# A change to a kernel

A Trainium2 kernel in raw Bass. Each change is traced through the code before it is run; then its result is given, and at the end why.

## The inputs

From the reference program:

~~~python
D_MODEL = 1024
BATCH = 1
SEQ = 1024
DEPTH = 2
DEC_BATCH = 8
DEC_SEQ = 4
PAST_LEN = 2048
PAGE_SIZE = 128
N_MIXERS = 4
GROUP_W = D_MODEL // N_MIXERS
HEAD_DIM = 64
N_HEADS = GROUP_W // HEAD_DIM
CONV_W = 3
DIL_PAIRS = ((128, 1), (512, 4), (2048, 16))
DIL_BLOCK = 128
MAX_WINDOW = 2048
DSA_TOPK = 256
DSA_QBLOCK = 128
IDX_HEADS = 4
IDX_DIM = 32
CHUNK = 128
GMLP_GROUPS = 4
ROPE_THETA = 500000.0
ROPE_FRAC = 4
D_FF = -(-8 * D_MODEL // (3 * 256)) * 256
EPS = 1e-6
SPLIT_SIZES = (GROUP_W,) * 9 + (IDX_HEADS * IDX_DIM, IDX_DIM, IDX_HEADS) + (GROUP_W,) * 2
PROJ_COLS = sum(SPLIT_SIZES)
ATTN_SCALE = HEAD_DIM ** -0.5
kernel_name = "hymba_conv_dilated_dsa_gmlp_step"
_drawn_inputs = setup_inputs
def setup_inputs(seed: int = 0) -> dict:
    key = jax.random.key(seed)
    ks = jax.random.split(key, 24)
    n_pages = PAST_LEN // PAGE_SIZE
    n_pool = (5 * DEC_BATCH * n_pages) // 4
    wb = min(MAX_WINDOW, PAST_LEN)
    def nrm(k, shape, s=1.0):
        return s * jax.random.normal(k, shape, jnp.float32)
    perm = jax.random.permutation(ks[8], n_pool)
    page_table = perm[:DEC_BATCH * n_pages].reshape(DEC_BATCH, n_pages).astype(jnp.int32)
    return {
        "x_prompt": nrm(ks[0], (BATCH, SEQ, D_MODEL)),
        "x_sample": nrm(ks[1], (DEC_BATCH, DEC_SEQ, D_MODEL)),
        "cache_conv_a": nrm(ks[2], (DEPTH, DEC_BATCH, CONV_W - 1, GROUP_W)),
        "cache_k_b": nrm(ks[3], (DEPTH, DEC_BATCH, wb, N_HEADS, HEAD_DIM)),
        "cache_v_b": nrm(ks[4], (DEPTH, DEC_BATCH, wb, N_HEADS, HEAD_DIM)),
        "cache_k_c": nrm(ks[5], (DEPTH, n_pool, PAGE_SIZE, N_HEADS, HEAD_DIM)),
        "cache_v_c": nrm(ks[6], (DEPTH, n_pool, PAGE_SIZE, N_HEADS, HEAD_DIM)),
        "cache_kidx_c": nrm(ks[7], (DEPTH, n_pool, PAGE_SIZE, IDX_DIM)),
        "page_table": page_table,
        "w_in": nrm(ks[9], (DEPTH, D_MODEL, PROJ_COLS), D_MODEL ** -0.5),
        "conv_w_a": nrm(ks[10], (DEPTH, CONV_W, GROUP_W), 0.5),
        "ln_g_d": 1.0 + nrm(ks[11], (DEPTH, GROUP_W), 0.05),
        "ln_b_d": nrm(ks[12], (DEPTH, GROUP_W), 0.02),
        "w_s_d": nrm(ks[13], (DEPTH, GMLP_GROUPS, CHUNK, CHUNK), CHUNK ** -0.5),
        "b_s_d": 1.0 + nrm(ks[14], (DEPTH, GMLP_GROUPS, CHUNK), 0.1),
        "w_o": nrm(ks[15], (DEPTH, D_MODEL, D_MODEL), D_MODEL ** -0.5),
        "w_gate": nrm(ks[16], (DEPTH, D_MODEL, D_FF), D_MODEL ** -0.5),
        "w_up": nrm(ks[17], (DEPTH, D_MODEL, D_FF), D_MODEL ** -0.5),
        "w_down": nrm(ks[18], (DEPTH, D_FF, D_MODEL), D_FF ** -0.5),
        "g_pre_mix": 1.0 + nrm(ks[19], (DEPTH, D_MODEL), 0.05),
        "g_post_mix": 1.0 + nrm(ks[20], (DEPTH, D_MODEL), 0.05),
        "g_pre_ffn": 1.0 + nrm(ks[21], (DEPTH, D_MODEL), 0.05),
        "g_post_ffn": 1.0 + nrm(ks[22], (DEPTH, D_MODEL), 0.05),
    }
def setup_inputs(seed=0):
    import zlib
    import numpy as np
    out = dict(_drawn_inputs(seed))
    spreads = {}
    factors = {'ln_b_d': 2.872}
    for name, (base, spread) in spreads.items():
        noise = np.random.default_rng([zlib.crc32(name.encode()), seed]).standard_normal(out[name].shape)
        drawn = base * np.exp(spread * noise) if base else spread * noise
        out[name] = __import__('jax').numpy.asarray(drawn.astype(out[name].dtype))
    for name, factor in factors.items():
        out[name] = (out[name] * factor).astype(out[name].dtype)
    return out
~~~

## The kernel

This version passes the check below. Parts that the changes do not touch are left out, as marked.

~~~python
from contextlib import ExitStack, contextmanager
import numpy as np
import concourse.bass as bass
from concourse import mybir
ALU = mybir.AluOpType
ACT = mybir.ActivationFunctionType
AX = mybir.AxisListType
F32 = mybir.dt.float32
BF16 = mybir.dt.bfloat16
I32 = mybir.dt.int32
F32R = mybir.dt.float32r
P = 128
D = 1024
DEPTH = 2
SEQ = 1024
DB, DT = 8, 4
PAST = 2048
PAGE = 128
PAGES = PAST // PAGE
POOL_PAGES = 5 * DB * PAGES // 4
GW = 256
NH, HD = 4, 64
IXH, IXD = 4, 32
TOPK = 256
FF = 2816
EPS = 1e-6
SCALE = HD ** -0.5
THETA = 500000.0
NEG = -1e30
TAKEN = -3e38
SQ = PAST // 4
SLOTS = [7, 6, 2, "s", 5, 4, 3]
KC = D // P
FC = FF // P
NS = DB * DT
TILES = SEQ // P + 1
PT = SEQ // P
# ... lines 38 to 46 left out
FAR_TILES = (PAST - 512) // 16 * DT // P
NEAR_TILES = 512 // P
BT = FAR_TILES + NEAR_TILES
CT = PAGES
# ... lines 51 to 59 left out
def constants():
# ... lines 61 to 73 left out
    own = hb[:, None] == b[None, :]
# ... lines 75 to 100 left out
    for name, half in (("rope_h", HD // 8), ("rope_i", IXD // 8)):
        inv = np.float32(THETA) ** (-np.arange(half, dtype=np.float32) / np.float32(half))
# ... lines 103 to 118 left out
        def sb(name, shape, dt=F32, stack=es):
            return stack.enter_context(nc.sbuf_tensor(name, shape, dt))
# ... lines 121 to 132 left out
        c.sb = sb
        c.ps = es.enter_context(nc.psum_tensor("ps", [P, NBANK, 512], F32))
        c.xpark = nc.dram_tensor("xpark", (P, KC * T), F32, kind="Internal").ap()
        c.ident = sb("ident", [P, P])
# ... lines 137 to 140 left out
        c.tables = sb("tables", [1, DB * PAGES], I32)
# ... lines 142 to 175 left out
def load_x(c, sem, st):
# ... lines 177 to 182 left out
    ps = c.ps
    with nc.Block() as block:
        @block.sync
        def _(sp):
# ... lines 187 to 190 left out
            for n in range(TILES):
# ... lines 192 to 194 left out
                src = io["x_prompt"][0, n * P:n * P + m, :] if n < PT else io["x_sample"].rearrange("b t d -> (b t) d")
# ... lines 196 to 222 left out
def store_y(c, sem, st):
# ... lines 224 to 228 left out
    ps = c.ps
    with nc.Block() as block:
        @block.sync
        def _(sp):
            for n in range(TILES):
                m = tok(n)
                sp.wait_ge(copied, 2 * (n + 1))
                dst = io["y_prompt"][0, n * P:n * P + m, :] if n < PT else io["y_sample"].rearrange("b t d -> (b t) d")
# ... lines 237 to 264 left out
    nc, io, ps, xT = c.nc, c.io, c.ps, c.xT
    sb = lambda n, shape: c.sb(f"a_{n}", shape, stack=st)
    g, sq, acc, rstd = sb("g", [P, KC]), sb("sq", [P, 2, T]), sb("acc", [P, T]), sb("rstd", [P, T])
    s = lambda n: c.layer_sem(f"a_{n}")
    g_in, parked, squared, added, summed, rooted, inverted, h_done = (
        s(n) for n in ("g_in", "parked", "squared", "added", "summed", "rooted", "inverted", "h_done"))
# ... lines 271 to 302 left out
    def sb(name, shape, dt=F32):
        return c.sb(name, shape, dt, stack=st)
    c.kT = {"b": c.xT[:, 0:2, :], "c": c.xT[:, 2:4, :]}
# ... lines 306 to 312 left out
    c.mask_c = sb("mask_c", [P, P * PT * (PT + 1) // 2], BF16)
    c.mask_s = sb("mask_s", [P, SQ + NS])
    c.vn = sb("vn", [P, TILES, GW])
    c.ext_p = sb("ext_p", [P, 2, SEQ + 2])
# ... lines 317 to 319 left out
def projections(c, st):
    nc, io, ps, hT, l = c.nc, c.io, c.ps, c.hT, c.l
    sb = lambda name, shape: c.sb(name, shape, stack=st)
# ... lines 323 to 340 left out
    TG = 4
    width = [sum(w for _, w in g) for g in groups]
    loads, at = [], [0, 0]
    for g, parts in enumerate(groups):
        at[g % 2] += 16 * len(parts)
        loads.append(at[g % 2])
    items = [(g, n) for g in range(TG) for n in range(TILES)]
# ... lines 348 to 362 left out
    with nc.Block() as block:
# ... lines 364 to 391 left out
        def _(pe):
            def turn(t):
# ... lines 394 to 429 left out
        def _(act):
# ... lines 431 to 445 left out
            for q in range(8):
                act.wait_ge(proj_done, NI + q + 1)
                i = NI + 3 * q
                for th in range(3):
                    a, b = th * TH, (th + 1) * TH
                    src = ps[:, (i + th) % 6, :]
# ... lines 452 to 457 left out
                    else:
                        dst = [None, None, c.mT[:, 0], c.mT[:, 1], c.acT[:, 0], c.acT[:, 1], c.mT[:, 6], c.mT[:, 7]][q]
# ... lines 460 to 532 left out
def conv_and_gate(c, st):
    nc, io, ps, l = c.nc, c.io, c.ps, c.l
    sb = lambda name, shape: c.sb(name, shape, stack=st)
# ... lines 536 to 551 left out
    with nc.Block() as block:
# ... lines 553 to 596 left out
        def _(dve):
# ... lines 598 to 610 left out
            nt = 0
# ... lines 612 to 638 left out
            for n in range(TILES):
                m = tok(n)
                dve.wait_ge(gated, n + 1)
                for k in range(2):
                    src, dst = ps[:, 4 + n % 2, k * P:k * P + m], gate_p[:, n % 2, k, 0:m]
                    b = bs[:, k, :]
                    if n == PT:
                        src, dst = (x.rearrange("p (b t) -> p b t", b=DB) for x in (src, dst))
# ... lines 647 to 652 left out
            dve.tensor_copy(state_t[:, :], ps[:NST, 3, 0:GW]).then_inc(state_copied, 1)
def select_keys(c, st):
    nc, io, ps, l = c.nc, c.io, c.ps, c.l
    sb = lambda name, shape, dt=F32: c.sb(name, shape, dt, stack=st)
    flat, used = c.hT[:, :, :].rearrange("p k t -> p (k t)"), [0]
    def of_h(*dims):
        a = used[0]
        used[0] += int(np.prod(dims))
        assert used[0] <= KC * T
        names = "abc"[:len(dims)]
        return flat[:, a:used[0]].rearrange(f"p ({' '.join(names)}) -> p {' '.join(names)}", **dict(zip(names, dims)))
    score = {n: of_h((n + 1) * P) for n in range(PT)[TOPK // P:]}
    score["s"] = sb("score_s", [P, SQ + NS])
    own, ixz = of_h(DB, P), of_h(DB, P)
# ... lines 667 to 670 left out
    room = relu[:, :, :, :].rearrange("p a b t -> p (a b t)").rearrange("p (a t) -> p a t", a=4)
    rep_heads, sum_quarter, new_ok = sb("rep_heads", [NS, P]), sb("sum_quarter", [P, 4, P]), sb("new_ok", [P, NS])
    same, before = sb("same_row", [P, P]), sb("before_row", [P, P])
# ... lines 674 to 677 left out
    slots = by_dve + by_act[0] + by_act[1]
# ... lines 679 to 696 left out
    items = [(n, a, min(512, (n + 1) * P - a)) for n in range(TOPK // P, PT) for a in range(0, (n + 1) * P, 512)]
# ... lines 698 to 700 left out
    with nc.Block() as block:
        @block.sync
        def _(sp):
            for dst, name in ((causal[:, :], "causal"), (own[:, :, :].rearrange("p b t -> p (b t)"), "own_col"), (rep_heads[:, :], "rep_heads"),
# ... lines 705 to 707 left out
                sp.dma_start(dst, io[name]).then_inc(in_, 16)
            for ch in range(HC):
                if ch >= 2:
                    sp.wait_ge(q["ki_turned"], 2 * (ch - 1))
                for b in range(DB):
                    for p_ in range(4):
                        i = b * PAGES + 4 * ch + p_
                        page = sp.value_load(c.tables[0:1, i:i + 1], min_val=0, max_val=POOL_PAGES - 1)
                        sp.dma_start(ki_in[32 * p_:32 * p_ + 32, ch % 2, b, :], page_keys[page]).then_inc(ki_sem[ch % 2], 16)
        @block.tensor
        def _(pe):
# ... lines 719 to 725 left out
            pe.wait_ge(relud, len(items))
# ... lines 727 to 731 left out
            pe.matmul(ps[:, 1, 0:IXH], rep_heads[:, :], c.wi[:NS, PT, :], start=True, stop=True).then_inc(q["w_up"], 1)
# ... lines 733 to 761 left out
        def _(act):
# ... lines 763 to 769 left out
            for i in range(2 * HC):
# ... lines 771 to 773 left out
                act.activation(ki_t[:, 4 * (i % 2):4 * (i % 2) + 4, :].rearrange("p b t -> p (b t)"), ps[:, 2, :], ACT.Copy).then_inc(q["ki_copied"], 1)
# ... lines 775 to 783 left out
            for j, x in enumerate(slots):
                N = SQ + NS if x == "s" else (x + 1) * P
                act.wait_ge(q["sel"], j + 1)
                dst = c.mask_s[:, :] if x == "s" else c.mask_c[:, mask_at(x)]
                act.activation(dst, room[:, 2 + j % 2, 0:N], ACT.Copy, bias=NEG, scale=-NEG).then_inc(q["mask"], 1)
        @block.vector
        def _(dve):
# ... lines 791 to 800 left out
            dve.tensor_copy(qi4[:, :, :, :], c.qi_tok[:, :].rearrange("p (h d) -> p h d", h=IXH).unsqueeze(2).to_broadcast([NS, 4, 4, IXD])).then_inc(q["qi4"], 1)
# ... lines 802 to 824 left out
            dve.tensor_tensor(ixz[:, :, :], ixf[:, :].unsqueeze(1).to_broadcast([P, DB, P]), own[:, :, :], ALU.mult).then_inc(q["ixz"], 1)
# ... lines 826 to 911 left out
            for j, x in enumerate(slots):
                X = score[x][:, :]
                N = X.shape[-1]
                above, equal, rank = room[:, 0, 0:N], room[:, 1, 0:N], room[:, 2 + j % 2, 0:N]
                step(dve.tensor_scalar(X, X, sign[:, at[x]], None, ALU.mult))
                if x == "s":
                    dve.tensor_scalar(above, X, kth[:, at[x]], None, ALU.is_gt, ALU.add, accum_out=part[:, :]).then_inc(q["part"], 1)
                    dve.wait_ge(q["part"], BITS + 3)
                    sum_quarters(count[:, at[x]])
                    dve.tensor_scalar(equal, X, kth[:, at[x]], None, ALU.is_equal, ALU.add, accum_out=part[:, :]).then_inc(q["part"], 1)
# ... lines 922 to 927 left out
                step(dve.tensor_scalar(rank_max[:, at[x]], count[:, at[x]], -1.0, TOPK + 0.5, ALU.mult, ALU.add))
                if j >= 2:
                    dve.wait_ge(q["mask"], j - 1)
                step(dve.tensor_tensor_scan(rank, equal, equal, 0.0, ALU.add, ALU.max))
# ... lines 932 to 934 left out
def attend_prompt(c, st):
    nc, io, ps = c.nc, c.io, c.ps
    sb = lambda name, shape, dt=F32: c.sb(name, shape, dt, stack=st)
    bias_b = sb("bias_b", [P, SEQ])
    S = sb("scores", [P, 2, SEQ])
    PTs = sb("probs_t", [P, 2, PT, P])
    O = sb("out_tok", [P, 2, GW])
    mx, sm, rs = sb("row_max", [P, 2]), sb("row_sum", [P, 2]), sb("row_inv", [P, 2])
    s = c.layer_sem
    in_, scored, biased, maxed, exped, turned, unloaded, pv_done, inv_done, out_done, o_turned, o_copied, s_freed = (
        s(f"at_{n}") for n in ("in", "scored", "biased", "maxed", "exped", "turned", "unloaded", "pv", "inv", "out", "o_turned", "o_copied", "s_freed"))
    jobs = [(x, n, h) for x in "bc" for n in range(PT) for h in range(NH)]
    batches = [(j, a, min(4, n + 1 - a)) for j, (x, n, h) in enumerate(jobs) for a in range(0, n + 1, 4)]
    of_job = [[b for b, (jj, _, _) in enumerate(batches) if jj == j] for j in range(len(jobs))]
    J = len(jobs)
    with nc.Block() as block:
# ... lines 951 to 954 left out
        def _(pe):
            def score(j):
# ... lines 957 to 960 left out
                N = (n + 1) * P
                for a in range(0, N, 512):
                    w = min(512, N - a)
                    ins = pe.matmul(ps[:, 2 * (j % 2) + a // 512, 0:w], c.mT[r:r + 64, c.chunk[x] + h // 2, cols(n)],
                                    c.kT[x][r:r + 64, h // 2, a:a + w], start=True, stop=True)
                ins.then_inc(scored, 1)
            def turn(j):
                pe.wait_ge(exped, j + 1)
                for b in of_job[j]:
                    _, a, nb = batches[b]
                    if b >= 2:
                        pe.wait_ge(unloaded, b - 1)
                    for q in range(nb):
                        ins = pe.transpose(ps[:, 4 + b % 2, q * P:(q + 1) * P], S[:, j % 2, (a + q) * P:(a + q + 1) * P], c.ident[:, :])
                    ins.then_inc(turned, 1)
            def values(j):
                x, n, h = jobs[j]
                pe.wait_ge(unloaded, of_job[j][-1] + 1)
                if j >= 1:
                    pe.wait_ge(out_done, j)
                for q in range(n + 1):
                    ins = pe.matmul(ps[:, 6, h * HD:(h + 1) * HD], PTs[:, j % 2, q, :], c.v[x][:, q, h * HD:(h + 1) * HD],
                                    start=(q == 0), stop=(q == n))
                ins.then_inc(pv_done, 1)
            def turn_out(t):
# ... lines 986 to 988 left out
                for k in range(2):
                    ins = pe.transpose(ps[:, 7, k * P:(k + 1) * P], O[:, t % 2, k * P:(k + 1) * P], c.ident[:, :])
                ins.then_inc(o_turned, 1)
            for j in range(J + 2):
                if j < J:
                    score(j)
                if 1 <= j <= J:
                    turn(j - 1)
                if j >= 2:
                    values(j - 2)
# ... lines 999 to 1002 left out
        def _(act):
            def unload(j):
                for b in of_job[j]:
                    _, a, nb = batches[b]
# ... lines 1007 to 1009 left out
                    act.activation(PTs[:, j % 2, a:a + nb, :].rearrange("p b t -> p (b t)"), ps[:, 4 + b % 2, 0:nb * P], ACT.Copy).then_inc(unloaded, 1)
            for j in range(J + 1):
                if j < J:
# ... lines 1013 to 1016 left out
                    act.activation(S[:, j % 2, 0:(n + 1) * P], S[:, j % 2, 0:(n + 1) * P], ACT.Exp, bias=mx[:, j % 2:j % 2 + 1],
                                   accum_out=sm[:, j % 2:j % 2 + 1]).then_inc(exped, 1)
# ... lines 1019 to 1021 left out
        def _(dve):
            def norm_out(j):
                x, n, h = jobs[j]
                dve.wait_ge(exped, j + 1)
                dve.reciprocal(rs[:, j % 2:j % 2 + 1], sm[:, j % 2:j % 2 + 1]).then_inc(inv_done, 1)
# ... lines 1027 to 1030 left out
                dve.tensor_scalar(O[:, (j // NH) % 2, h * HD:(h + 1) * HD], ps[:, 6, h * HD:(h + 1) * HD], rs[:, j % 2:j % 2 + 1],
                                  None, ALU.mult).then_inc(out_done, 1)
            def copy_out(t):
                x, n, _ = jobs[t * NH]
                dve.wait_ge(o_turned, t + 1)
                dve.tensor_copy(c.mT[:, c.chunk[x]:c.chunk[x] + 2, cols(n)],
                                ps[:, 7, 0:GW].rearrange("p (k t) -> p k t", k=2)).then_inc(o_copied, 1)
            dve.wait_ge(in_, 16)
            for j in range(J + 2):
                if j < J:
                    x, n, h = jobs[j]
                    N = (n + 1) * P
                    dve.wait_ge(scored, j + 1)
                    if j >= 2:
                        dve.wait_ge(turned, of_job[j - 2][-1] + 1)
                    bias = bias_b[:, SEQ - N:SEQ] if x == "b" else c.mask_c[:, mask_at(n)]
                    dve.scalar_tensor_tensor(out=S[:, j % 2, 0:N], in0=ps[:, 2 * (j % 2):2 * (j % 2) + 2, :].rearrange("p b t -> p (b t)")[:, 0:N],
                                             scalar=SCALE, in1=bias, op0=ALU.mult, op1=ALU.add).then_inc(biased, 1)
                    dve.wait_ge(biased, j + 1)
                    dve.tensor_reduce(mx[:, j % 2:j % 2 + 1], S[:, j % 2, 0:N], AX.X, ALU.max, negate=True).then_inc(maxed, 1)
                if j >= 2:
                    norm_out(j - 2)
                    if (j - 2) % NH == 1 and j - 2 > NH:
                        copy_out((j - 2) // NH - 1)
            copy_out(J // NH - 1)
def attend_sample(c, st):
    nc, io, ps, l = c.nc, c.io, c.ps, c.l
    sb = lambda name, shape, dt=F32: c.sb(name, shape, dt, stack=st)
    flat, used = c.hT[:, :, :].rearrange("p k t -> p (k t)"), [0]
    def of_h(*dims):
        a = used[0]
        used[0] += int(np.prod(dims))
# ... lines 1063 to 1293 stand in the diff
    def __init__(self, c, st, name, blocks, raw, hi, lo):
        self.blocks, self.raw, self.hi, self.lo = blocks, raw, hi, lo
        s = lambda n: c.layer_sem(f"{name}_{n}")
        self.loaded = [s(f"w_loaded{i}") for i in range(2)]
        self.hi_done, self.lo_done, self.used = s("w_hi"), s("w_lo"), s("w_used")
    def load(self, sp, j):
        src = self.blocks[j]
        if j >= 2:
            sp.wait_ge(self.lo_done, j - 1)
        sp.dma_start(self.raw[:, j % 2, 0:src.shape[1], :], src).then_inc(self.loaded[j % 2], 16)
    def split_hi(self, act, j):
        K = self.blocks[j].shape[1]
        act.wait_ge(self.loaded[j % 2], 16 * (j // 2 + 1))
        if j >= 2:
            act.wait_ge(self.used, j - 1)
        act.activation(self.hi[:, j % 2, 0:K, :], self.raw[:, j % 2, 0:K, :], ACT.Copy).then_inc(self.hi_done, 1)
    def split_lo(self, pool, j):
        K = self.blocks[j].shape[1]
        pool.wait_ge(self.hi_done, j + 1)
        pool.tensor_tensor(self.lo[:, j % 2, 0:K, :], self.raw[:, j % 2, 0:K, :], self.hi[:, j % 2, 0:K, :].bitcast(F32),
                           ALU.subtract).then_inc(self.lo_done, 1)
    def multiply(self, pe, j, out, x_hi, x_lo, before_chunk=None):
        K = self.blocks[j].shape[1]
        pe.wait_ge(self.lo_done, j + 1)
        for k in range(K):
            if before_chunk:
                before_chunk(k)
            for i, (w, x) in enumerate(((self.hi, x_hi), (self.hi, x_lo), (self.lo, x_hi))):
# ... lines 1322 to 1325 left out
def mix_out(c, st):
    nc, io, ps, l, xT, mT = c.nc, c.io, c.ps, c.l, c.xT, c.mT
    sb = lambda n, shape, dt=F32: c.sb(f"wo_{n}", shape, dt, stack=st)
# ... lines 1329 to 1333 left out
    x_in, g_in, m_hi, m_lo, copied, squared, added, summed, rooted, inverted, scaled, x_done, x_sq, x_add, h_raw, h_hi, h_lo, parked = (
        s(n) for n in ("x_in", "g_in", "m_hi", "m_lo", "copied", "squared", "added", "summed", "rooted", "inverted", "scaled",
                       "x_done", "x_sq", "x_add", "h_raw", "h_hi", "h_lo", "parked"))
    banks = lambda d: ps[:, 3 * (d % 2):3 * (d % 2) + 3, 0:TH]
    with nc.Block() as block:
# ... lines 1339 to 1351 left out
        def _(pe):
# ... lines 1353 to 1356 left out
            for r, total in enumerate((added, x_add)):
# ... lines 1358 to 1366 left out
        def _(act):
            W.split_hi(act, 0)
            for k in range(KC):
                act.activation(c.act_hi[:, k, :], mT[:, k, :], ACT.Copy).then_inc(m_hi, 1)
# ... lines 1371 to 1377 left out
            for r in range(2):
                act.wait_ge(summed, r + 1)
                act.activation(by3(rstd[:, :]), ps[:, 0:3, 0:TH], ACT.Sqrt, bias=c.eps[:, 0:1], scale=1.0 / D).then_inc(rooted, 1)
                for k in range(KC):
# ... lines 1382 to 1386 left out
                    else:
                        act.wait_ge(h_raw, k + 1)
                        act.activation(c.act_hi[:, k, :], mT[:, k, :], ACT.Copy).then_inc(h_hi, 1)
# ... lines 1390 to 1399 left out
        def _(dve):
# ... lines 1401 to 1409 left out
            dve.reciprocal(rstd[:, :], rstd[:, :]).then_inc(inverted, 1)
# ... lines 1411 to 1413 left out
            for k in range(KC):
# ... lines 1415 to 1417 left out
                dve.tensor_tensor(xT[:, k, :], xT[:, k, :], mT[:, k, :], ALU.add).then_inc(x_done, 1)
            dve.wait_ge(rooted, 2)
            dve.reciprocal(rstd[:, :], rstd[:, :]).then_inc(inverted, 1)
# ... lines 1421 to 1429 left out
def add_squares(pool, acc, sq, k, squared, added):
# ... lines 1431 to 1433 left out
    pool.tensor_tensor(acc[:, :], acc[:, :], sq[:, k % 2, :], ALU.add).then_inc(added, 1)
def ffn(c, st):
    nc, io, ps, l = c.nc, c.io, c.ps, c.l
    fT = c.xT
    PART = KC
    parts = [list(range(a, min(a + PART, FC))) for a in range(0, FC, PART)]
# ... lines 1440 to 1462 left out
    with nc.Block() as block:
# ... lines 1464 to 1468 left out
        def _(pe):
            for j, (kind, p_, i) in enumerate(kinds):
                if j >= 2 and j % 2 == 0:
                    pe.wait_ge(freed[0], j // 2)
                elif j >= 2:
                    prev = kinds[j - 2]
                    if prev[0] == "up":
                        pe.wait_ge(mul_done, sum(len(x) for x in parts[:prev[1]]) + prev[2] + 1)
# ... lines 1477 to 1502 left out
        def _(dve):
            n = 0
            for j, (kind, p_, i) in enumerate(kinds):
# ... lines 1506 to 1520 left out
                else:
                    dve.tensor_tensor(by3(fT[:, i, :]), banks(j), by3(fT[:, i, :]), ALU.add).then_inc(freed[j % 2], 1)
def ffn_norm(c, st):
    nc, io, ps, l, xT = c.nc, c.io, c.ps, c.l, c.xT
    sb = lambda n, shape: c.sb(f"fn_{n}", shape, stack=st)
# ... lines 1526 to 1529 left out
    with nc.Block() as block:
# ... lines 1531 to 1541 left out
        def _(act):
# ... lines 1543 to 1547 left out
            act.activation(by3(rstd[:, :]), ps[:, 0:3, 0:TH], ACT.Sqrt, bias=c.eps[:, 0:1], scale=1.0 / D).then_inc(rooted, 1)
        @block.vector
        def _(dve):
# ... lines 1551 to 1553 left out
            dve.reciprocal(rstd[:, :], rstd[:, :]).then_inc(inverted, 1)
            dve.wait_ge(inverted, 1)
            dve.wait_ge(x_in, 32)
            for k in range(KC):
                dve.scalar_tensor_tensor(out=xT[:, k, :], in0=xT[:, k, :], scalar=g[:, k:k + 1], in1=rstd[:, :],
                                         op0=ALU.mult, op1=ALU.mult).then_inc(scaled, 1)
                if k:
                    dve.wait_ge(scaled, k)
                    dve.tensor_tensor(xT[:, k - 1, :], xT[:, k - 1, :], xin[:, k - 1, :], ALU.add).then_inc(x_done, 1)
            dve.wait_ge(scaled, KC)
            dve.tensor_tensor(xT[:, KC - 1, :], xT[:, KC - 1, :], xin[:, KC - 1, :], ALU.add).then_inc(x_done, 1)
# ... lines 1565 to 1573 left out
def build(nc, shapes):
    io = {n: nc.dram_tensor(f"in_{n}", sh, dt, kind="ExternalInput").ap() for n, (sh, dt) in shapes.items()}
    for n, sh in _OUTS:
        io[n] = nc.dram_tensor(f"out_{n}", sh, F32, kind="ExternalOutput").ap()
# ... lines 1578 to 1587 left out
~~~

## The check

Each version is built for the chip and then run in the instruction-level simulator with its race detector on. The run must end, and the outputs must be finite and agree with the reference within bounds. A version can fail by a data race, a semaphore race, a deadlock, NaN or inf, wrong values, a read of memory that it has not written, or a refusal by the build. The simulator fills memory that was never written with NaN and refuses most reads of bytes that still belong to an earlier tile.

## Change 1, to the kernel above

~~~diff
--- before.py
+++ after.py
@@ -1063,231 +1063,264 @@
         assert used[0] <= KC * T
         names = "abc"[:len(dims)]
         return flat[:, a:used[0]].rearrange(f"p ({' '.join(names)}) -> p {' '.join(names)}", **dict(zip(names, dims)))
+    tiles = {"b": BT, "c": CT}
     own = of_h(DB, P)
+    qz = {x: of_h(2, DB, P) for x in "bc"}
+    S = {x: of_h(tiles[x] * P + NS) for x in "bc"}
+    qf = {x: sb(f"q_rows_{x}", [P, 2, P]) for x in "bc"}
     rep_quarter = sb("rep_quarter", [P, 4, P])
     bias_sb = sb("bias_sb", [P, BT * P + NS])
-    qf = sb("q_rows", [P, 2, P])
-    qz = of_h(2, DB, P)
-    kin = sb("k_in", [P, 3, 4, GW])
+    KSLOTS, VSLOTS = 4, 4
+    kin = sb("k_in", [P, KSLOTS, 4, GW])
     kt = c.acT.rearrange("p k t -> p (k t)")[:, 0:2048].rearrange("p (i a t) -> p i a t", i=2, a=2)
-    S = of_h(PAST + NS)
-    PTs = sb("probs_s_t", [P, PAGES + 1, P])
+    PTs = {x: sb(f"probs_s_t_{x}", [P, tiles[x] + 1, P]) for x in "bc"}
     VP = 8
-    vin = sb("v_in", [P, 2, VP, GW])
-    mx, sm, rs = sb("max_s", [P, 1]), sb("sum_s", [P, 1]), sb("inv_s", [P, 1])
+    rooms = [sb("v_in", [P, VP * GW])[:, :], c.vn[:, 0:VP, :].rearrange("p t n -> p (t n)"),
+             c.ext_p[:, :, :].rearrange("p k t -> p (k t)")[:, 0:VP * GW], c.mask_c[:, 0:2 * VP * GW].bitcast(F32)]
+    vin = [room.rearrange("p (t n) -> p t n", t=VP) for room in rooms]
+    mx, sm, rs = ({x: sb(f"{n}_{x}", [P, 1]) for x in "bc"} for n in ("max_s", "sum_s", "inv_s"))
     s = c.layer_sem
-    names = ("const", "qf", "qz", "k_turned", "k_copied",
+    names = ("const", "qf", "qz", "k_turned", "k0_copied", "k1_copied",
              "qk", "masked", "new_keys", "s_copied", "max", "exp", "inv", "norm", "p_turned", "p_copied", "pv", "out")
     q = {n: s(f"sm_{n}") for n in names}
-    k_sem = [s(f"sm_k_in{i}") for i in range(3)]
-    v_sem = [s(f"sm_v_in{i}") for i in range(2)]
+    k_sem = [[s(f"sm_k_in{u}_{i}") for i in range(KSLOTS)] for u in range(2)]
+    v_sem = [[s(f"sm_v_in{u}_{i}") for i in range(VSLOTS)] for u in range(2)]
     scol = slice(SEQ, T)
     pool = {"k": io["cache_k_c"][l].rearrange("g s h d -> g s (h d)"), "v": io["cache_v_c"][l].rearrange("g s h d -> g s (h d)")}
     win = {"k": io["cache_k_b"][l].rearrange("b s h d -> b s (h d)"), "v": io["cache_v_b"][l].rearrange("b s h d -> b s (h d)")}
-    chunks = {"b": [(0, 4), (4, BT - 4)], "c": [(4 * i, 4) for i in range(CT // 4)]}
-    kitems = [(x, ci, a, nt, b) for x in "cb" for ci, (a, nt) in enumerate(chunks[x]) for b in range(DB)]
-    vitems = {"c": [(b, a, VP) for b in range(DB) for a in range(0, CT, VP)], "b": [(b, 0, BT) for b in range(DB)]}
-    vall = [("c", *v) for v in vitems["c"]] + [("b", *v) for v in vitems["b"]]
-    def window_tile(dst, which, b, t):
-        if t < FAR_TILES:
+    chunks = {"b": [(0, FAR_TILES), (FAR_TILES, NEAR_TILES)], "c": [(4 * i, 4) for i in range(CT // 4)]}
+    kitems = [(x, ci, a, nt, b) for x in "bc" for ci, (a, nt) in enumerate(chunks[x]) for b in range(DB)]
+    NKB = len(chunks["b"]) * DB
+    vitems = [("b", b, 0, BT) for b in range(DB)] + [("c", b, a, VP) for b in range(DB) for a in range(0, CT, VP)]
+    NVB = DB
+    values_after = {NKB + 8 + 3 * j: j for j in range(NVB)}
+    assert max(values_after) < len(kitems)
+    TURN_AT = NKB + 7
+    EXP_AT = NKB
+    def parts(which, x, b, a, nt, dst):
+        if x == "c":
+            return [(b * PAGES + a + t, dst[:, t, :], pool[which]) for t in range(nt)]
+        out = []
+        for t in range(a, min(a + nt, FAR_TILES)):
             src = win[which][b, t * 16 * (P // DT):(t + 1) * 16 * (P // DT), :].rearrange("(g r) n -> g r n", r=16)[:, 0:DT, :]
-            return dst, src
-        a = PAST - 512 + (t - FAR_TILES) * P
-        return dst, win[which][b, a:a + P, :]
-    kat, vat = [], []
-    cnt = [0] * 3
-    for i, (x, ci, a, nt, b) in enumerate(kitems):
-        cnt[i % 3] += 16 * nt
-        kat.append(cnt[i % 3])
-    cnt = [0] * 2
-    for i, (x, b, a, nt) in enumerate(vall):
-        cnt[i % 2] += 16 * nt
-        vat.append(cnt[i % 2])
-    VOFF = len(vitems["c"])
+            out.append((None, dst[:, t - a, :], src))
+        if a + nt > FAR_TILES:
+            src = win[which][b, PAST - 512:PAST, :].rearrange("(t p) n -> p t n", p=P)
+            out.append((None, dst[:, FAR_TILES - a:BT - a, :], src))
+        return out
+    k_parts = [parts("k", x, b, a, nt, kin[:, i % KSLOTS]) for i, (x, ci, a, nt, b) in enumerate(kitems)]
+    v_parts = [parts("v", x, b, a, nt, vin[i % VSLOTS]) for i, (x, b, a, nt) in enumerate(vitems)]
+    def wait_loads(pe, parts_of, sems, slots, i):
+        for u in range(2):
+            n = sum(len(parts_of[j][u::2]) for j in range(i % slots, i + 1, slots))
+            pe.wait_ge(sems[u][i % slots], 16 * n)
+    pgroups = [(x, a, min(4, tiles[x] - a)) for x in "bc" for a in range(0, tiles[x], 4)]
+    pgroups = [g for g in pgroups if g[0] == "b"] + [("b", BT, 0)] + [g for g in pgroups if g[0] == "c"] + [("c", CT, 0)]
+    NGB = sum(1 for g in pgroups if g[0] == "b")
+    def fetch(eng, transfers, done):
+        for place, dst, src in transfers:
+            if place is not None:
+                src = src[eng.value_load(c.tables[0:1, place:place + 1], min_val=0, max_val=POOL_PAGES - 1)]
+            eng.dma_start(dst, src).then_inc(done, 16)
+    ask_v = {NKB + 2 * j: j for j in range(VSLOTS)}
+    ask_v.update({i + 1: VSLOTS + j for i, j in values_after.items()})
+    def load_k(eng, turn, i):
+        if i >= KSLOTS:
+            eng.wait_ge(q["k_turned"], 2 * (i - KSLOTS + 1))
+        fetch(eng, k_parts[i][turn::2], k_sem[turn][i % KSLOTS])
+    def load_v(eng, turn, i):
+        if i >= VSLOTS:
+            eng.wait_ge(q["pv"], i - VSLOTS + 1)
+        fetch(eng, v_parts[i][turn::2], v_sem[turn][i % VSLOTS])
+    def load_step(eng, turn, i):
+        if i + KSLOTS < len(kitems):
+            load_k(eng, turn, i + KSLOTS)
+        if i in ask_v:
+            load_v(eng, turn, ask_v[i])
+    def load_rest(eng, turn):
+        for j in range(max(v for i, v in ask_v.items() if i < len(kitems)) + 1, len(vitems)):
+            load_v(eng, turn, j)
     with nc.Block() as block:
         @block.sync
         def _(sp):
             for dst, name in ((own[:, :, :].rearrange("p b t -> p (b t)"), "own_col"), (rep_quarter[:, :, :].rearrange("p q r -> p (q r)"), "rep_quarter"),
                               (bias_sb[:, :], "bias_sb")):
                 sp.dma_start(dst, io[name]).then_inc(q["const"], 16)
-            def load_k(i):
-                x, ci, a, nt, b = kitems[i]
-                if i >= 3:
-                    sp.wait_ge(q["k_turned"], 2 * (i - 2))
-                for t in range(nt):
-                    dst = kin[:, i % 3, t, :]
-                    if x == "c":
-                        page = sp.value_load(c.tables[0:1, b * PAGES + a + t:b * PAGES + a + t + 1], min_val=0, max_val=POOL_PAGES - 1)
-                        sp.dma_start(dst, pool["k"][page]).then_inc(k_sem[i % 3], 16)
-                    else:
-                        d_, s_ = window_tile(dst, "k", b, a + t)
-                        sp.dma_start(d_, s_).then_inc(k_sem[i % 3], 16)
-            def load_v(i):
-                x, b, a, nt = vall[i]
-                if i >= 2:
-                    sp.wait_ge(q["pv"], i - 1)
-                for t in range(nt):
-                    dst = vin[:, i % 2, t, :]
-                    if x == "c":
-                        page = sp.value_load(c.tables[0:1, b * PAGES + a + t:b * PAGES + a + t + 1], min_val=0, max_val=POOL_PAGES - 1)
-                        sp.dma_start(dst, pool["v"][page]).then_inc(v_sem[i % 2], 16)
-                    else:
-                        d_, s_ = window_tile(dst, "v", b, a + t)
-                        sp.dma_start(d_, s_).then_inc(v_sem[i % 2], 16)
-            nkc = sum(1 for k in kitems if k[0] == "c")
-            for i in range(nkc):
-                load_k(i)
-            load_v(0)
-            load_v(1)
-            for i in range(2, VOFF):
-                load_v(i)
-            for i in range(nkc, len(kitems)):
-                load_k(i)
-            for i in range(VOFF, len(vall)):
-                load_v(i)
+            for i in range(KSLOTS):
+                load_k(sp, 0, i)
+            for i in range(len(kitems)):
+                load_step(sp, 0, i)
+            load_rest(sp, 0)
         @block.tensor
         def _(pe):
-            si = 0
-            nki = 0
-            for xi, x in enumerate("cb"):
-                pe.wait_ge(q["qz"], 2 * (xi + 1))
-                for ci, (a, nt) in enumerate(chunks[x]):
-                    sbank = si % 2
-                    if si >= 2:
-                        pe.wait_ge(q["s_copied"], si - 1)
-                    for b in range(DB):
-                        i = nki
-                        pe.wait_ge(k_sem[i % 3], kat[i])
-                        for hp in range(2):
-                            if i >= 1:
-                                pe.wait_ge(q["k_copied"], 2 * (i - 1) + hp + 1)
-                            for t in range(nt):
-                                ins = pe.transpose(ps[:, 2 + hp, t * P:(t + 1) * P], kin[:, i % 3, t, hp * P:(hp + 1) * P], c.ident[:, :])
-                            ins.then_inc(q["k_turned"], 1)
-                        for hp in range(2):
-                            pe.wait_ge(q["k_copied"], 2 * i + hp + 1)
-                            ins = pe.matmul(ps[:, sbank, 0:nt * P], qz[:, hp, b, :], kt[:, i % 2, hp, 0:nt * P],
-                                            start=(b == 0 and hp == 0), stop=(x == "b" and b == DB - 1 and hp == 1))
-                        ins.then_inc(q["qk"], 1)
-                        if x == "c" and b == DB - 1:
-                            pe.wait_ge(q["const"], 48)
-                            pe.matmul(ps[:, sbank, 0:512], rep_quarter[:, ci, :], c.mask_s[:, 0:SQ],
-                                      start=False, stop=True).then_inc(q["masked"], 1)
-                        nki += 1
-                    si += 1
-                if si >= 2:
-                    pe.wait_ge(q["s_copied"], si - 1)
+            si, gi = [0], [0]
+            def turn_probs(x):
+                pe.wait_ge(q["norm"], 1 if x == "b" else 2)
+                while gi[0] < len(pgroups) and pgroups[gi[0]][0] == x:
+                    g, (_, a, nt) = gi[0], pgroups[gi[0]]
+                    if g >= 2:
+                        pe.wait_ge(q["p_copied"], g - 1)
+                    if nt == 0:
+                        ins = pe.transpose(ps[:NS, 4 + g % 2, 0:P], S[x][:, a * P:a * P + NS], c.ident[:, :])
+                    for t in range(nt):
+                        ins = pe.transpose(ps[:, 4 + g % 2, t * P:(t + 1) * P], S[x][:, (a + t) * P:(a + t + 1) * P], c.ident[:, :])
+                    ins.then_inc(q["p_turned"], 1)
+                    gi[0] += 1
+            def values(i):
+                x, b, a, nt = vitems[i]
+                if i in (0, NVB):
+                    pe.wait_ge(q["p_copied"], NGB if x == "b" else len(pgroups))
+                    if x == "c":
+                        pe.wait_ge(q["out"], 4)
+                    for hp in range(2):
+                        pe.matmul(ps[:, 6 + hp, 0:64], c.v[x][:NS, PT, hp * P:(hp + 1) * P], PTs[x][:NS, tiles[x], hp * 64:(hp + 1) * 64],
+                                  start=True, stop=False, skip_group_check=True)
+                wait_loads(pe, v_parts, v_sem, VSLOTS, i)
+                for t in range(nt):
+                    for hp in range(2):
+                        fin = i in (NVB - 1, len(vitems) - 1) and t == nt - 1
+                        ins = pe.matmul(ps[:, 6 + hp, 0:64].rearrange("p (h r) -> p h r", h=2)[:, :, b * DT:(b + 1) * DT],
+                                        vin[i % VSLOTS][:, t, hp * P:(hp + 1) * P],
+                                        PTs[x][:, a + t, hp * 64:(hp + 1) * 64].rearrange("p (h r) -> p h r", h=2)[:, :, b * DT:(b + 1) * DT],
+                                        start=False, stop=fin, skip_group_check=True)
+                ins.then_inc(q["pv"], 1)
+            def turn_keys(i):
+                x, ci, a, nt, b = kitems[i]
+                wait_loads(pe, k_parts, k_sem, KSLOTS, i)
                 for hp in range(2):
-                    ins = pe.matmul(ps[:, si % 2, 0:NS], qf[:, hp, :], c.kT[x][:, hp, scol], start=(hp == 0), stop=(hp == 1 and x == "b"))
+                    if i >= 1:
+                        pe.wait_ge(q[f"k{hp}_copied"], i)
+                    for t in range(nt):
+                        ins = pe.transpose(ps[:, 2 + hp, t * P:(t + 1) * P], kin[:, i % KSLOTS, t, hp * P:(hp + 1) * P], c.ident[:, :])
+                    ins.then_inc(q["k_turned"], 1)
+            def scores(i):
+                x, ci, a, nt, b = kitems[i]
+                if b == 0:
+                    pe.wait_ge(q["qz"], 2 if x == "b" else 4)
+                    if si[0] >= 2:
+                        pe.wait_ge(q["s_copied"], si[0] - 1)
+                for hp in range(2):
+                    pe.wait_ge(q[f"k{hp}_copied"], i + 1)
+                    ins = pe.matmul(ps[:, si[0] % 2, 0:nt * P], qz[x][:, hp, b, :], kt[:, i % 2, hp, 0:nt * P],
+                                    start=(b == 0 and hp == 0), stop=(x == "b" and b == DB - 1 and hp == 1))
+                ins.then_inc(q["qk"], 1)
+                if b < DB - 1:
+                    return
                 if x == "c":
-                    ins = pe.matmul(ps[:, si % 2, 0:NS], rep_quarter[:, 3, :], c.mask_s[:, SQ:], start=False, stop=True)
+                    pe.matmul(ps[:, si[0] % 2, 0:SQ], rep_quarter[:, ci, :], c.mask_s[:, 0:SQ], start=False, stop=True).then_inc(q["masked"], 1)
+                si[0] += 1
+                if ci < len(chunks[x]) - 1:
+                    return
+                if si[0] >= 2:
+                    pe.wait_ge(q["s_copied"], si[0] - 1)
+                for hp in range(2):
+                    ins = pe.matmul(ps[:, si[0] % 2, 0:NS], qf[x][:, hp, :], c.kT[x][:, hp, scol], start=(hp == 0), stop=(hp == 1 and x == "b"))
+                if x == "c":
+                    ins = pe.matmul(ps[:, si[0] % 2, 0:NS], rep_quarter[:, 3, :], c.mask_s[:, SQ:], start=False, stop=True)
                 ins.then_inc(q["new_keys"], 1)
-                si += 1
-                tiles = CT if x == "c" else BT
-                pe.wait_ge(q["norm"], xi + 1)
-                for bt in range((tiles + 3) // 4 + 1):
-                    gi = bt + (0 if x == "c" else CT // 4 + 1)
-                    if gi >= 2:
-                        pe.wait_ge(q["p_copied"], gi - 1)
-                    if bt == (tiles + 3) // 4:
-                        ins = pe.transpose(ps[:NS, 4 + gi % 2, 0:P], S[:, tiles * P:tiles * P + NS], c.ident[:, :])
-                    else:
-                        for t in range(min(4, tiles - 4 * bt)):
-                            ins = pe.transpose(ps[:, 4 + gi % 2, t * P:(t + 1) * P], S[:, (4 * bt + t) * P:(4 * bt + t + 1) * P], c.ident[:, :])
-                    ins.then_inc(q["p_turned"], 1)
-                pe.wait_ge(q["p_copied"], CT // 4 + 1 if x == "c" else CT // 4 + 1 + (BT + 3) // 4 + 1)
-                if xi == 1:
-                    pe.wait_ge(q["out"], 4)
-                for hp in range(2):
-                    pe.matmul(ps[:, 6 + hp, 0:64], c.v[x][:NS, PT, hp * P:(hp + 1) * P], PTs[:NS, tiles, hp * 64:(hp + 1) * 64],
-                              start=True, stop=False, skip_group_check=True)
-                for vi, (b, a, nt) in enumerate(vitems[x]):
-                    i = vi + (0 if x == "c" else VOFF)
-                    pe.wait_ge(v_sem[i % 2], vat[i])
-                    for t in range(nt):
-                        for hp in range(2):
-                            fin = vi == len(vitems[x]) - 1 and t == nt - 1
-                            ins = pe.matmul(ps[:, 6 + hp, 0:64].rearrange("p (h r) -> p h r", h=2)[:, :, b * DT:(b + 1) * DT],
-                                            vin[:, i % 2, t, hp * P:(hp + 1) * P],
-                                            PTs[:, a + t, hp * 64:(hp + 1) * 64].rearrange("p (h r) -> p h r", h=2)[:, :, b * DT:(b + 1) * DT],
-                                            start=False, stop=fin, skip_group_check=True)
-                    ins.then_inc(q["pv"], 1)
+                si[0] += 1
+            pe.wait_ge(q["const"], 48)
+            for i in range(len(kitems) + 1):
+                if i < len(kitems):
+                    turn_keys(i)
+                if i >= 1:
+                    scores(i - 1)
+                if i == TURN_AT:
+                    turn_probs("b")
+                if i in values_after:
+                    values(values_after[i])
+            turn_probs("c")
+            for i in range(NVB, len(vitems)):
+                values(i)
         @block.scalar
         def _(act):
-            def exps(xi):
-                N = (CT if xi == 0 else BT) * P + NS
-                act.wait_ge(q["max"], xi + 1)
-                act.activation(S[:, 0:N], S[:, 0:N], ACT.Exp, bias=mx[:, 0:1], accum_out=sm[:, 0:1]).then_inc(q["exp"], 1)
+            def exps(x):
+                act.wait_ge(q["max"], 1 if x == "b" else 2)
+                act.activation(S[x][:, :], S[x][:, :], ACT.Exp, bias=mx[x][:, 0:1], accum_out=sm[x][:, 0:1]).then_inc(q["exp"], 1)
+            def copy_probs(x):
+                for g, (x_, a, nt) in enumerate(pgroups):
+                    if x_ != x:
+                        continue
+                    act.wait_ge(q["p_turned"], g + 1)
+                    if nt == 0:
+                        act.activation(PTs[x][:NS, a, :], ps[:NS, 4 + g % 2, 0:P], ACT.Copy).then_inc(q["p_copied"], 1)
+                    else:
+                        act.activation(PTs[x][:, a:a + nt, :].rearrange("p b t -> p (b t)"), ps[:, 4 + g % 2, 0:nt * P], ACT.Copy).then_inc(q["p_copied"], 1)
+            for i in range(KSLOTS):
+                load_k(act, 1, i)
             for i, (x, ci, a, nt, b) in enumerate(kitems):
                 if i >= 2:
                     act.wait_ge(q["qk"], i - 1)
-                for hp in range(2):
-                    act.wait_ge(q["k_turned"], 2 * i + hp + 1)
-                    act.activation(kt[:, i % 2, hp, 0:nt * P], ps[:, 2 + hp, 0:nt * P], ACT.Copy).then_inc(q["k_copied"], 1)
-                if i == CT // 4 * DB - 1:
-                    exps(0)
-            exps(1)
+                act.wait_ge(q["k_turned"], 2 * i + 1)
+                act.activation(kt[:, i % 2, 0, 0:nt * P], ps[:, 2, 0:nt * P], ACT.Copy).then_inc(q["k0_copied"], 1)
+                load_step(act, 1, i)
+                if i == EXP_AT:
+                    exps("b")
+                if i == TURN_AT:
+                    copy_probs("b")
+            exps("c")
+            copy_probs("c")
+            load_rest(act, 1)
         @block.vector
         def _(dve):
             dve.wait_ge(q["const"], 48)
-            si, gi = 0, 0
-            for xi, x in enumerate("cb"):
-                if xi:
-                    dve.wait_ge(q["new_keys"], 1)
-                dve.memset(qf[:, :, :], 0.0).then_inc(q["qf"], 1)
-                dve.wait_ge(q["qf"], 3 * xi + 1)
+            for x in "bc":
+                dve.memset(qf[x][:, :, :], 0.0).then_inc(q["qf"], 1)
+            dve.wait_ge(q["qf"], 2)
+            for xi, x in enumerate("bc"):
                 for hp in range(2):
                     for hl in range(2):
                         h = 2 * hp + hl
-                        ins = dve.tensor_copy(qf[64 * hl:64 * hl + 64, hp, h * NS:(h + 1) * NS],
+                        ins = dve.tensor_copy(qf[x][64 * hl:64 * hl + 64, hp, h * NS:(h + 1) * NS],
                                               c.mT[64 * hl:64 * hl + 64, c.chunk[x] + hp, scol])
-                    ins.then_inc(q["qf"], 1)
-                dve.wait_ge(q["qf"], 3 * xi + 3)
+                ins.then_inc(q["qf"], 1)
+                dve.wait_ge(q["qf"], 3 + xi)
                 for hp in range(2):
-                    dve.tensor_tensor(qz[:, hp, :, :], qf[:, hp, :].unsqueeze(1).to_broadcast([P, DB, P]), own[:, :, :], ALU.mult).then_inc(q["qz"], 1)
-                for ci, (a, nt) in enumerate(chunks[x]):
-                    if x == "c":
-                        dve.wait_ge(q["masked"], ci + 1)
-                        dve.tensor_scalar(S[:, a * P:(a + nt) * P], ps[:, si % 2, 0:nt * P], SCALE, None, ALU.mult).then_inc(q["s_copied"], 1)
-                    else:
-                        if ci == 0:
-                            dve.wait_ge(q["p_turned"], CT // 4 + 1)
-                        dve.wait_ge(q["qk"], DB * (CT // 4 + ci + 1))
-                        dve.scalar_tensor_tensor(out=S[:, a * P:(a + nt) * P], in0=ps[:, si % 2, 0:nt * P], scalar=SCALE,
-                                                 in1=bias_sb[:, a * P:(a + nt) * P], op0=ALU.mult, op1=ALU.add).then_inc(q["s_copied"], 1)
-                    si += 1
-                tiles = CT if x == "c" else BT
-                N = tiles * P + NS
-                dve.wait_ge(q["new_keys"], xi + 1)
-                if x == "c":
-                    dve.tensor_scalar(S[:, tiles * P:N], ps[:, si % 2, 0:NS], SCALE, None, ALU.mult).then_inc(q["s_copied"], 1)
-                else:
-                    dve.scalar_tensor_tensor(out=S[:, tiles * P:N], in0=ps[:, si % 2, 0:NS], scalar=SCALE, in1=bias_sb[:, tiles * P:N],
-                                             op0=ALU.mult, op1=ALU.add).then_inc(q["s_copied"], 1)
-                si += 1
-                dve.wait_ge(q["s_copied"], si)
-                dve.tensor_reduce(mx[:, :], S[:, 0:N], AX.X, ALU.max, negate=True).then_inc(q["max"], 1)
-                dve.wait_ge(q["exp"], xi + 1)
-                dve.reciprocal(rs[:, :], sm[:, :]).then_inc(q["inv"], 1)
-                dve.wait_ge(q["inv"], xi + 1)
-                dve.tensor_scalar(S[:, 0:N], S[:, 0:N], rs[:, 0:1], None, ALU.mult).then_inc(q["norm"], 1)
-                if xi:
-                    dve.wait_ge(q["pv"], VOFF)
-                nb = (tiles + 3) // 4
-                for bt in range(nb + 1):
-                    dve.wait_ge(q["p_turned"], gi + 1)
-                    if bt == nb:
-                        ins = dve.tensor_copy(PTs[:NS, tiles, :], ps[:NS, 4 + gi % 2, 0:P])
-                    else:
-                        w = min(4, tiles - 4 * bt)
-                        ins = dve.tensor_copy(PTs[:, 4 * bt:4 * bt + w, :].rearrange("p b t -> p (b t)"), ps[:, 4 + gi % 2, 0:w * P])
-                    ins.then_inc(q["p_copied"], 1)
-                    gi += 1
-                dve.wait_ge(q["pv"], VOFF if x == "c" else len(vall))
+                    dve.tensor_tensor(qz[x][:, hp, :, :], qf[x][:, hp, :].unsqueeze(1).to_broadcast([P, DB, P]), own[:, :, :], ALU.mult).then_inc(q["qz"], 1)
+            def copy_out(x):
+                dve.wait_ge(q["pv"], NVB if x == "b" else len(vitems))
                 for hp in range(2):
                     for hl in range(2):
                         dve.tensor_copy(c.mT[64 * hl:64 * hl + 64, c.chunk[x] + hp, scol],
                                         ps[64 * hl:64 * hl + 64, 6 + hp, hl * NS:(hl + 1) * NS]).then_inc(q["out"], 1)
+            def copy_keys(i):
+                _, _, _, nt, _ = kitems[i]
+                if i >= 2:
+                    dve.wait_ge(q["qk"], i - 1)
+                dve.wait_ge(q["k_turned"], 2 * i + 2)
+                dve.tensor_copy(kt[:, i % 2, 1, 0:nt * P], ps[:, 3, 0:nt * P]).then_inc(q["k1_copied"], 1)
+            si = 0
+            copy_keys(0)
+            for xi, x in enumerate("bc"):
+                for ci, (a, nt) in enumerate(chunks[x]):
+                    for b in range(DB):
+                        i = (NKB if x == "c" else 0) + ci * DB + b + 1
+                        if i < len(kitems):
+                            copy_keys(i)
+                    if x == "c":
+                        dve.wait_ge(q["masked"], ci + 1)
+                        dve.tensor_scalar(S[x][:, a * P:(a + nt) * P], ps[:, si % 2, 0:nt * P], SCALE, None, ALU.mult).then_inc(q["s_copied"], 1)
+                    else:
+                        dve.wait_ge(q["qk"], DB * (ci + 1))
+                        dve.scalar_tensor_tensor(out=S[x][:, a * P:(a + nt) * P], in0=ps[:, si % 2, 0:nt * P], scalar=SCALE,
+                                                 in1=bias_sb[:, a * P:(a + nt) * P], op0=ALU.mult, op1=ALU.add).then_inc(q["s_copied"], 1)
+                    si += 1
+                N = tiles[x] * P
+                dve.wait_ge(q["new_keys"], xi + 1)
+                if x == "c":
+                    dve.tensor_scalar(S[x][:, N:], ps[:, si % 2, 0:NS], SCALE, None, ALU.mult).then_inc(q["s_copied"], 1)
+                else:
+                    dve.scalar_tensor_tensor(out=S[x][:, N:], in0=ps[:, si % 2, 0:NS], scalar=SCALE, in1=bias_sb[:, N:],
+                                             op0=ALU.mult, op1=ALU.add).then_inc(q["s_copied"], 1)
+                si += 1
+                dve.wait_ge(q["s_copied"], si)
+                dve.tensor_reduce(mx[x][:, :], S[x][:, :], AX.X, ALU.max, negate=True).then_inc(q["max"], 1)
+                dve.wait_ge(q["exp"], xi + 1)
+                dve.reciprocal(rs[x][:, :], sm[x][:, :]).then_inc(q["inv"], 1)
+                dve.wait_ge(q["inv"], xi + 1)
+                dve.tensor_scalar(S[x][:, :], S[x][:, :], rs[x][:, 0:1], None, ALU.mult).then_inc(q["norm"], 1)
+            copy_out("b")
+            copy_out("c")
 def by3(ap):
     return ap.rearrange("p (a t) -> p a t", a=3)
 class WeightStream:
~~~

### Trace

1. The diff, in order.
 - `of_h` now carves `own`, `qz` per x and `S` per x; `qf` doubles.
 - `kin` goes from 3 to 4 slots. `PTs`, `mx`, `sm` and `rs` become per x.
 - `vin` becomes four rooms: `v_in`, `c.vn`, `c.ext_p` and `c.mask_c` bitcast.
 - `k_copied` splits into `k0_copied` and `k1_copied`; `k_sem` and `v_sem` become 2×4 each.
 - Chunk order becomes b then c; b chunks are (0,3) and (3,4). The four near tiles arrive in one DMA.
 - Loads are split between sync and scalar.
 - PE turns keys one item ahead and interleaves `turn_probs` and `values`.
 - ACT copies bank 2 and the probabilities. DVE copies bank 3.

2. Constants. FAR_TILES = 1536//16*4//128 = 3, NEAR_TILES = 4, BT = 7, CT = 16. There are 16 + 32 = 48 `kitems`, NKB = 16, and 8 + 16 = 24 `vitems`. `values_after` maps 24, 27, ..., 45 to 0..7, and the assert 45 < 48 holds. TURN_AT = 23, EXP_AT = 16.

3. Does `of_h` overflow? 1024 + 2·2048 + (896+32) + (2048+32) = 8128, against KC*T = 8·1056 = 8448. It fits. SBUF per partition: `qf` +1024 B, `kin` +4096, `PTs` +4096, `v_in` −8192, small tiles +12: about +1 KiB. The absolute total cannot be formed.

4. Do the borrowed rooms hold 2048 floats? `c.vn` gives 8·256 of 9·256. `c.ext_p` has 2·1026 = 2052, of which 2048 are taken. `c.mask_c` has 4608 bf16; 4096 of them make 2048 floats. The last printed use of `mask_c` is in `attend_prompt`, an earlier Block. This block uses `c.mask_s`, `c.v` and `c.kT`, which are not borrowed. The printed lines show no later reader of `vn` or `ext_p`; their other uses are left out.

5. Load contents. Item 0 (far) has 3 parts: sync 2, scalar 1. Item 8 (near) has one part, on sync, with destination `dst[:, 0:4, :]` and source row t*128+p from PAST-512. That matches the old `a = PAST - 512 + (t - FAR_TILES) * P`. A c key item has 4 parts, 2/2. A b value item has 3+1, 2/2, tiles 0..6. A c value item has 4/4. All parts keep the F32 dtype, so no DMA casts on a hardware queue; the Trainium skill gives SP and ACT as the queues of that kind.

6. Can a load wait pass early? Slot 0, item 4: sync count 2+2 = 4, wait 64; scalar 1+1, wait 32. Item 8: sync 5, wait 80; scalar 2, wait 32. Loads for item i+4 go out only after `k_turned` reaches 2*(i+1), which PE signals after both load waits of item i. Only one item's transfers per slot semaphore are outstanding, and every wait asks for the full sum. Values use `pv` ≥ i-3 the same way: load 4 waits 1, load 23 waits 20. No mixing.

7. Banks 2 and 3, and `kt`. Before item i PE waits `k0_copied` ≥ i for bank 2 and `k1_copied` ≥ i for bank 3. `scores(i)` waits i+1 on each. Writers of `kt[:, i % 2]` wait `qk` ≥ i-1, meaning `scores(i-2)` is complete. Items 0, 1, 24 and 47 all fit. Each semaphore has one incrementing engine.

8. Score banks. b chunks use banks 0 and 1. New keys (si = 2) go to bank 0 after `s_copied` ≥ 1. `scores(16)` uses bank 1 after 2, `scores(24)` bank 0 after 3. The last new keys have si = 7, bank 1, after 6. DVE reads follow `qk` ≥ 8 or 16, `masked`, or `new_keys`. The mask matmul has start=False after the chunk's items in the same bank. Transposes between them go to other banks, so no clearing reaches an open group.

9. Does the b end deadlock? DVE copies items 9..16 and then waits `qk` ≥ 16. PE at i=16 runs `turn_keys(16)`, which needs item 15 copied on both sides (true), then `scores(15)`. `copy_keys(16)` needs `qk` ≥ 15, from `scores(14)` at i=15. ACT at i=16 copies bank 2, `load_k(20)` waits `k_turned` ≥ 34 (just reached), `load_v(0)` waits nothing, and `exps("b")` waits max. DVE supplies max after `new_keys`, then receives exp. PE at 17 needs only item 16 copied, already done. It proceeds.

10. Does TURN_AT cross? PE at 23 turns item 23, scores 22, then waits `norm` ≥ 1. DVE passed norm b before `copy_keys(17)`. ACT at 23 copies item 23, `load_k(27)` waits 48 (already turned), then `copy_probs("b")`. Group 2 waits `p_copied` ≥ 1, group 0's. PE at 24 then has item 23 copied. DVE's `copy_keys(24)` waits `qk` ≥ 23 and `k_turned` ≥ 50, both reachable; `masked` 1 comes in `scores(23)`. This closes.

11. Value asks: 16, 18, 20, 22 for 0..3; 25, 28, ..., 46 for 4..11. Load 4 at step 25 waits `pv` ≥ 1, from `values(0)` at 24. Load 11 at step 46 waits 8, from `values(7)` at 45. Value 7 is asked at 34, needing `pv` 4 from `values(3)` at 33. The rest are 12..23. ACT reaches them after `copy_probs("c")`, and `values(8)` to `values(11)` are already requested, so PE frees slots.

12. Banks 6 and 7 at the switch. PE's c start waits `p_copied` ≥ 8 and `out` ≥ 4. DVE issues `copy_out("b")` after norm c, waiting `pv` ≥ 8, which holds from i=45. `turn_probs("c")` needs `norm` 2, earlier on DVE. There is no cycle, and bank 6 is not rewritten before its copy. Probability groups: b is g = 0..2, c is g = 3..7. Group 3 uses bank 5 after `p_copied` ≥ 2, covering g = 1.

13. `qf` now signals once per x, after four copies. Was the earlier copy's completion lost? VectorE is strict FIFO per the Trainium skill, and all four copies precede the signalling one on that engine; the wait is 3, then 4. PE waits `qz` 2 or 4, which implies the `qf` writes. The memsets are waited at 2. Copies of `mT` chunk c into `qf` precede `copy_out`.

14. New reads: `PTs["b"]` index 7 is written on NS rows and read on NS rows. Near-chunk `kt` is 512 wide; far is 384, written and read. `S[x]` is full before the reduce: 384+512+32 = 928, and 2048+32. `bias_sb[:, N:]` is 32 wide. `c.tables` is now read by ACT as well; its load is in omitted setup, and SP already read it in an earlier Block. All are covered.

15. Forecast. No fault was found in the counts. The riskiest access is the DMA into borrowed `mask_c`, `ext_p` and `vn`, closed by block ordering after `attend_prompt` and by `eng.wait_ge(q["pv"], i - VSLOTS + 1)` on reuse. What remains is the unformed SBUF and semaphore totals (+12 semaphores) and hidden users of those rooms. A pass is expected.

Verdict before the run: it passes the check (chance of passing: 79 in 100).

### Result

The version passed the check.

## Why change 1 passed

A near version deadlocked:

~~~text
DeadlockException: Deadlock detected!
simulate(): machine quiescent with 7 timeline(s) still parked — deadlock:
  Core 0: PE waits for SP, SP waits for PE.
  The program has branches, so an instruction said to be still to come may never run.
  Core 0: PE is stuck at I-12175 (EventSemaphore, just before kernel.py:1182): sm_v_in0_3 (Sem223) is 0 and must be >= 32. SP I-10066 (DMACopy, kernel.py:1124) would add 16, but comes 11 instructions after I-10024, where SP is stuck; 17 more instructions would add to it.
[cut]
~~~

From that version to this one:

~~~diff
--- before.py
+++ after.py
@@ -1123,5 +1123,5 @@
                 src = src[eng.value_load(c.tables[0:1, place:place + 1], min_val=0, max_val=POOL_PAGES - 1)]
             eng.dma_start(dst, src).then_inc(done, 16)
-    ask_v = {NKB + 3 * j: j for j in range(VSLOTS)}
+    ask_v = {NKB + 2 * j: j for j in range(VSLOTS)}
     ask_v.update({i + 1: VSLOTS + j for i, j in values_after.items()})
     def load_k(eng, turn, i):
~~~

The easiest place to break is the table of value loads. `values_after` has keys 24, 27, ..., 45, so `ask_v.update(...)` writes keys 25, 28, ..., 46 for loads 4 to 11. `ask_v = {NKB + 2 * j: j for j in range(VSLOTS)}` gives keys 16, 18, 20, 22 for loads 0 to 3. No key repeats, and `load_rest` starts at 12, so all 24 value loads are issued.

The near version used `NKB + 3 * j`: keys 16, 19, 22, 25. The update replaces 25→3 with 25→4, so load 3 is never issued on either queue, and `load_rest` does not reach back for it. At i = 33 PE runs `values(3)`, whose sync share is two transfers. That is the message: `sm_v_in0_3` is 0 and must be >= 32.

The SP DMA named as the next adder is likely load 7, the next user of slot 3, asked at step 34. SP is likely parked before it in `load_k` for item 38, which needs `k_turned` at 70, while PE has turned items only through 33 and stands at 68. The rule, unique keys so that every load is asked once, comes from the code (a dict update overwrites); the message confirms the missing increments.

The trace in hindsight. The forecast was right. Step 11 decided it: it listed both key sets, 16 to 22 and 25 to 46, correctly, and tied loads 4, 7 and 11 to an earlier `pv`. It never asked whether the sets could collide, and step 15 named the borrowed rooms as the riskiest access, so the near fault's mechanism was not reached.

Step 13 is false in "all four copies precede the signalling one": the fourth copy itself signals, so three precede it. Step 9 is too narrow in "PE at 17 needs only item 16 copied": `scores(16)` also waits for `qz` at 4 and `s_copied` at 2, both of which DVE reaches, so its conclusion stands.

Steps 4 and 15 rested partly on left-out uses of `vn` and `ext_p`, and step 14 on omitted setup of `c.tables`. The pass settles these for the simulator, along with the unformed SBUF and semaphore totals; on a chip, not run.

To carry over. When a schedule of loads is a dict built by one comprehension and then updated by another, list the keys of both and check that none repeats and that each load index survives, since an overwritten key drops a load and leaves its consumer waiting.
